# Transformer layer with gated convolution, latent attention and top-4 expert routing

A Trainium2 kernel in raw Bass, and a series of changes to it. Each change is traced through the code, then its result is given.

The kernel computes one layer for 256 tokens and 16 meta positions: a gated convolution and latent attention are mixed into `h1`, and then each token goes to 4 of 32 experts, whose blocks hold 64 slots each. Every engine runs its own instruction stream inside one block, and semaphores order the instructions of different engines. In the expert phase the sync queue streams weights into two gate-up buffers `gu` and one down buffer `dn`, while the tensor engine runs `gate_up`, `gather`, `turn`, `turn_act`, `down` and `scatter` for each block and keeps the totals in PSUM banks 0 to 3. Banks 4 to 7 are `G`, `U`, `X` and `Y`; the scalar and vector engines read them between the products. A last loop, with a trip count read at run time, handles experts that have more tokens than slots.

## The inputs

The reference program's inputs, by name, type and shape:

~~~text
x: float32 [1, 256, 1024]
meta_tokens: float32 [16, 1024]
attn_norm_w: float32 [1, 1024]
w_in: float32 [1, 1024, 3488]
conv_dw_w: float32 [1, 31, 512]
conv_dw_b: float32 [1, 512]
conv_ln_w: float32 [1, 512]
conv_ln_b: float32 [1, 512]
conv_pw2_w: float32 [1, 512, 1024]
q_a_norm_w: float32 [1, 256]
w_q_b: float32 [1, 256, 768]
kv_a_norm_w: float32 [1, 128]
w_kv_b: float32 [1, 128, 1024]
q_norm_w: float32 [1, 96]
k_norm_w: float32 [1, 96]
w_o_mla: float32 [1, 512, 1024]
gate_b: float32 [1, 2048]
w_out: float32 [1, 1024, 1024]
ffn_norm_w: float32 [1, 1024]
router_w: float32 [1, 1024, 32]
router_b: float32 [1, 32]
w_gate_up: float32 [1, 32, 1024, 2048]
b_gate_up: float32 [1, 32, 2048]
w_down: float32 [1, 32, 1024, 1024]
b_down: float32 [1, 32, 1024]
~~~

## The kernel

This version passes the check below. Parts that the changes do not touch are left out, as marked.

~~~python
from contextlib import ExitStack
import numpy as np
import concourse.bass as bass
from concourse import mybir
F32 = mybir.dt.float32
BF16 = mybir.dt.bfloat16
I32 = mybir.dt.int32
U32 = mybir.dt.uint32
ALU = mybir.AluOpType
ACT = mybir.ActivationFunctionType
AX_X = mybir.AxisListType.X
P = 128
D = 1024
KD = D // P
SEQ = 256
META = 16
L = SEQ + META
CONV = 512
CT = CONV // P
TAPS = 31
PAD = TAPS - 1 - META
H = 8
NOPE, ROPE, VD = 64, 32, 64
HD = NOPE + ROPE
QL = 256
KVL = 128
COL_Q = 2 * CONV
COL_KV = COL_Q + QL
COL_G = COL_KV + KVL + ROPE
E = 32
TOPK = 4
FF = 1024
SLOTS = 64
EXTRA = SEQ * TOPK // SLOTS
LIMIT, ALPHA = 7.0, 1.702
EPS = 1e-6
NEG = -1e30
SCALE = float(HD) ** -0.5
C_ID, C_ONE, C_TRI, C_MASK, C_IOTA, C_RK, C_RQ, C_END = 0, 128, 256, 384, 656, 912, 1008, 1072
R_ATTN, R_DWB, R_LNW, R_LNB, R_QA, R_KVA, R_GB, R_END = 0, 8, 12, 16, 20, 22, 23, 39
# ... lines 41 to 54 left out
def bank_plan():
    plan, turns = {}, [[] for _ in range(8)]
    def add(job, bank, release, value):
        plan[job] = (bank, len(turns[bank]), (release, value))
        turns[bank].append(job)
# ... lines 60 to 82 left out
    for j in range(4):
        add(("yc", j), [0, 1, 6, 7][j], "mix_ready", j + 1)
    for t in range(2):
        for c in range(2):
# ... lines 87 to 96 left out
def layer(nc, a, out):
    plan, turns = bank_plan()
    ctx = ExitStack()
    with ctx:
        named = {}
        def sem(name):
            named[name] = ctx.enter_context(nc.semaphore(name))
            return named[name]
        GU, DN, W = 16384, 8192, 12248
        arena = ctx.enter_context(nc.sbuf_tensor("arena", [P, 2 * GU + DN + W], F32))
        psum = ctx.enter_context(nc.psum_tensor("psum", [P, 8, 512], F32))
        def words(at, n):
            return arena[:, at:at + n]
        def grid(at, x, y):
            return words(at, x * y).rearrange("p (x y) -> p x y", x=x)
        A0, B0, D0, W0 = 0, GU, 2 * GU, 2 * GU + DN
        gu = [[words((A0, B0)[i] + 2048 * k, 2048) for k in range(KD)] for i in range(2)]
        dn = [grid(D0 + 2048 * i, 2, 1024) for i in range(4)]
        RING = 6
        win = [grid(A0 + 2048 * s, KD, 256) for s in range(RING)]
        at = A0 + 2048 * RING
        hnT = grid(at, KD, L); at += KD * L
        qnT = grid(at, 2, SEQ); at += 2 * SEQ
        ckvn = words(at, L); at += L
# ... lines 121 to 127 left out
        gT = grid(B0, 16, SEQ)
        mixT = grid(B0 + 4096, KD, SEQ)
        hc = grid(B0 + 6144, CT, PAD + L)
        sqc = grid(B0 + 6144, CT, SEQ)
# ... lines 132 to 135 left out
        xn = grid(B0 + 2048, 2, D)
        xnT = grid(B0 + 4096, KD, SEQ)
        rest = grid(B0 + 6144, 2, D)
        at = B0 + 8192
# ... lines 140 to 144 left out
        rows = grid(B0 + 8192, 2, P)
        wout = grid(B0 + 8192, KD, D)
        const = words(W0, C_END)
        at = W0 + C_END
# ... lines 149 to 151 left out
        WB = at
# ... lines 153 to 169 left out
        bdown = words(at, D)
        xe = [grid(at + 512 * i, KD, SLOTS) for i in range(2)]; at += 1024
        sT = [grid(at + 512 * i, 4, P) for i in range(2)]; at += 1024
        fnw = words(at, D)
        rwt = grid(at + D, KD, E)
        lgT = words(at + D + 256, SEQ)
        tk = words(at + D + 512, 512)
# ... lines 177 to 187 left out
        def cols(i, n):
            return small[:, i:i + n]
# ... lines 190 to 204 left out
        in_wout, in_res, in_router, in_bias = sem("in_wout"), sem("in_res"), sem("in_router"), sem("in_bias")
        in_gu = [[sem(f"in_gu{i}_{k}") for k in range(KD)] for i in range(2)]
        in_dn = [sem(f"in_dn{i}") for i in range(4)]
        for name in ("cols_clear pads_clear hcpad_clear bias_clear par_ready xss_ready xvar_ready xroot_ready xs_ready hn_ready "
                     "squares kpe_ready lvar_ready lroot_ready lat_ready csig_ready convin_ready v_ready "
                     "kraw_ready qraw_ready khvar_ready khroot_ready qhvar_ready qhroot_ready k_ready q_ready "
                     "kT_ready qT_ready max_ready exp_ready prob_ready probT_ready gT_ready oT_ready conv_ready "
                     "lncent_ready lnsq_ready lnvar_ready lnroot_ready lny_ready silu_ready ymix_ready mix_ready "
                     "h1_ready h1ss_ready h1var_ready h1root_ready xn_ready xnT_ready hi_ready rest_ready "
                     "mid_ready split_ready lgT_ready logits_ready top_ready exp4_ready mask_ready rank_ready "
                     "cnt_ready gate_ready gateT_ready front_done overflow_ready gu_done dn_done built gathered "
                     "xe_ready turned sT_ready g_ready a_step sg_ready act_ready aT_done aT_ready y_ready scattered "
                     "fin_act fin_dve stored").split():
            sem(name)
        S = type("Semaphores", (), named)
        block = ctx.enter_context(nc.Block())
        TR = [P, P, META]
# ... lines 222 to 228 left out
        def span(t):
            return META + P * (t + 1)
        @block.sync
        def _(sp):
# ... lines 233 to 260 left out
            sp.dma_start(pw2, a["conv_pw2_w"][0].rearrange("(k p) c -> p k c", p=P)).then_inc(in_pw2, 16)
            for i in range(10, len(pieces)):
                load_win(i)
            def load_gu(e, i, k):
                if isinstance(e, int):
                    src = weights_gu[e, k * P:(k + 1) * P, :]
                else:
                    src = weights_gu[bass.ds(e, 1), k * P:(k + 1) * P, :].rearrange("a p c -> (a p) c")
                sp.dma_start(gu[i][k], src).then_inc(in_gu[i][k], 16)
            def load_dn(e, i):
                src = weights_dn[e:e + 1] if isinstance(e, int) else weights_dn[bass.ds(e, 1)]
                src = src[:, 2 * i * P:(2 * i + 2) * P, :].rearrange("a (k p) c -> p (a k) c", p=P)
                sp.dma_start(dn[i], src).then_inc(in_dn[i], 16)
            for k in range(2, 6):
                sp.wait_ge(*piece_used["g", k])
                load_gu(0, 0, k)
            sp.wait_ge(S.oT_ready, 4)
            sp.dma_start(wout, a["w_out"][0].rearrange("(k p) c -> p k c", p=P)).then_inc(in_wout, 16)
            for t in range(2):
                sp.dma_start(xres[:, t, :], x[t * P:(t + 1) * P, :]).then_inc(in_res, 16)
            sp.dma_start(fnw, a["ffn_norm_w"][0].partition_broadcast(P)
                         ).then_inc(in_router, 16)
            sp.dma_start(rwt, a["router_w"][0].rearrange("(k p) e -> p k e", p=P)).then_inc(in_router, 16)
            for k in (0, 1, 6, 7):
                load_gu(0, 0, k)
            sp.wait_ge(S.mix_ready, 4)
            for i in range(4):
                load_dn(0, i)
            sp.wait_ge(S.h1_ready, 4)
            for k in range(4, 8):
                load_gu(1, 1, k)
            sp.wait_ge(S.front_done, 1)
            for k in range(4):
                load_gu(1, 1, k)
            def next_gu(n, u):
                for k in range(KD):
                    sp.wait_ge(S.gu_done, 8 * (n - 2) + (k + 1))
                    load_gu(n, u, k)
            def next_dn(n):
                for i in range(4):
                    sp.wait_ge(S.dn_done, 4 * (n - 1) + (i + 1))
                    load_dn(n, i)
            with sp.Fori(0, E // 2 - 2) as it:
                for u in range(2):
                    next_gu(2 * it + (2 + u), u)
                    next_dn(2 * it + (1 + u))
            next_gu(E - 2, 0)
            next_dn(E - 3)
            next_dn(E - 2)
            next_gu(E - 1, 1)
            next_dn(E - 1)
            sp.wait_ge(S.overflow_ready, 1)
            count = sp.value_load(ovni[0:1, :], min_val=0, max_val=EXTRA)
            with sp.If(count > 0):
                with sp.Fori(0, count) as j:
                    e = sp.value_load(ove[0:1, bass.ds(j, 1)], min_val=0, max_val=E - 1)
                    sp.wait_ge(S.gu_done, 8 * j + 8 * E)
                    for k in range(KD):
                        load_gu(e, 0, k)
                    sp.wait_ge(S.dn_done, 4 * j + 4 * E)
                    for i in range(4):
                        load_dn(e, i)
            for i in range(4):
                sp.wait_ge(S.fin_act if i < 2 else S.fin_dve, i % 2 + 1)
                sp.dma_start(out[0, (i // 2) * P:(i // 2 + 1) * P, (i % 2) * 512:(i % 2 + 1) * 512], ysb[:, i, :]
                             ).then_inc(S.stored, 16)
            sp.wait_ge(S.stored, 64)
        @block.gpsimd
        def _(pool):
            nc.gpsimd.memset(small, 1.0).then_inc(S.cols_clear, 1)
            for src, row, n in [("attn_norm_w", R_ATTN, 8), ("conv_dw_b", R_DWB, 4), ("conv_ln_w", R_LNW, 4),
                                ("conv_ln_b", R_LNB, 4), ("q_a_norm_w", R_QA, 2), ("kv_a_norm_w", R_KVA, 1),
                                ("gate_b", R_GB, 16)]:
                pool.dma_start(rows[row:row + n, 0, :], a[src][0].rearrange("(r c) -> r c", c=P)
                               ).then_inc(in_rows, 16)
            pool.dma_start(rows[0:TAPS * CT, 1, :], a["conv_dw_w"][0].rearrange("j (c p) -> (j c) p", p=P)
                           ).then_inc(in_rows, 16)
            pool.wait_ge(S.cols_clear, 1)
            with nc.allow_non_contiguous_dma(reason="one value a partition"):
                for to, src in [(knc, "k_norm_w"), (qnc, "q_norm_w")]:
                    pool.dma_start(to[0:NOPE, :], a[src][0, 0:NOPE].rearrange("(p a) -> p a", a=1)
                                   ).then_inc(in_cols, 16)
                pool.dma_start(rbc[0:E, :], a["router_b"][0].rearrange("(p a) -> p a", a=1)).then_inc(in_cols, 16)
            for to, src in [(knr, "k_norm_w"), (qnr, "q_norm_w")]:
                pool.dma_start(to, a[src][0, NOPE:HD].partition_broadcast(P)
# ... lines 346 to 360 left out
        def _(pe):
            mm = nc.tensor.matmul
            def fill(job):
                bank, turn, _ = plan[job]
                if turn:
                    release, value = plan[turns[bank][turn - 1]][2]
                    pe.wait_ge(named[release], value)
                return psum[:, bank, :]
            def filled(job, ins):
                ins.then_inc(bank_full[plan[job][0]], 1)
# ... lines 371 to 387 left out
            def project(b, piece, c0, m, n0, n):
                slot, value = piece_at[piece]
                pe.wait_ge(in_win[slot], value)
                for k in range(KD):
                    last = mm(b, win[slot][:, k, c0:c0 + m], hnT[:, k, n0:n0 + n], start=(k == 0),
                              stop=(k == KD - 1))
                return last
            filled("ckv", project(fill("ckv")[:, 0:L], "kv", 0, P, 0, L))
# ... lines 396 to 400 left out
            def conv_tile(j):
                filled(("ca", j), project(fill(("ca", j))[:, 0:L], ("c", j), 0, P, 0, L))
                filled(("cg", j), project(fill(("cg", j))[:, 0:L], ("c", j), P, P, 0, L))
# ... lines 404 to 434 left out
            conv_tile(3)
            pe.wait_ge(S.k_ready, 1)
            for t in range(3):
                r = TR[t]
# ... lines 439 to 453 left out
            def scores(s):
                h, t = s // 2, s % 2
                filled(("s", s), mm(fill(("s", s))[:, 0:span(t)], qT[0:HD, h, t * P:(t + 1) * P],
                                    kT[0:HD, h, 0:span(t)], start=True, stop=True))
# ... lines 458 to 485 left out
            def mixer(job, w, act_t):
                b = fill(job)
                for i in range(2):
                    m = 2 * job[1] + i
                    for k in range(4):
                        last = mm(b[:, i * SEQ:(i + 1) * SEQ], w[:, k, m * P:(m + 1) * P], act_t[:, k, :],
                                  start=(k == 0), stop=(k == 3))
                filled(job, last)
# ... lines 494 to 508 left out
            held = {(t, c): fill(("ho", t, c)) for t in range(2) for c in range(2)}
            for k in range(KD):
                pe.wait_ge(S.mix_ready, k // 2 + 1)
                for t in range(2):
                    for c in range(2):
                        last = mm(held[t, c], mixT[:, k, t * P:(t + 1) * P], wout[:, k, c * 512:(c + 1) * 512],
                                  start=(k == 0), stop=(k == KD - 1))
                        if k == KD - 1:
                            filled(("ho", t, c), last)
            for t in range(2):
# ... lines 519 to 527 left out
            b = fill("lgt")[0:E, 0:SEQ]
            for k in range(KD):
                last = mm(b, rwt[:, k, :], xnT[:, k, :], start=(k == 0), stop=(k == KD - 1))
            filled("lgt", last)
            pe.wait_ge(S.lgT_ready, 1)
# ... lines 533 to 538 left out
            mm(b[:, 0:E], tri, maskt[:, 0, :], start=True, stop=True)
            mm(b[:, E:2 * E], tri, maskt[:, 1, :], start=True, stop=False)
            filled("rank", mm(b[:, E:2 * E], ones, maskt[:, 0, :], start=False, stop=True))
            b = fill("cnt")
            mm(b[:, 0:E], ones, maskt[:, 0, :], start=True, stop=False)
            filled("cnt", mm(b[:, 0:E], ones, maskt[:, 1, :], start=False, stop=True))
            pe.wait_ge(S.gate_ready, 1)
            b = fill("gt")
            for t in range(2):
                last = nc.tensor.transpose(b[0:E, t * P:(t + 1) * P], gate[:, t, :], ident)
            filled("gt", last)
            def total(t, c):
                return psum[:, 2 * t + c, :]
            for bank in range(4):
                release, value = plan[turns[bank][-1]][2]
                pe.wait_ge(named[release], value)
            for t in range(2):
                for c in range(2):
                    mm(total(t, c), ident, h1[:, t, c * 512:(c + 1) * 512], start=True, stop=False,
                       skip_group_check=True)
            pe.wait_ge(S.gateT_ready, 1)
            pe.wait_ge(in_bias, 32)
            pe.wait_ge(S.split_ready, 2)
            for t in range(2):
                for c in range(2):
                    last = mm(total(t, c), lgT[0:E, t * P:(t + 1) * P], bdown[0:E, c * 512:(c + 1) * 512],
                              start=False, stop=False, skip_group_check=True)
            last.then_inc(S.front_done, 1)
            for bank in range(4, 8):
                release, value = plan[turns[bank][-1]][2]
                pe.wait_ge(named[release], value)
            G, U, X, Y = (psum[:, bank, :] for bank in range(4, 8))
            def gather(n, i):
                pe.wait_ge(S.built, n + 1)
                if not isinstance(n, int) or n:
                    pe.wait_ge(S.sT_ready, n)
                for k in range(KD):
                    for t in range(2):
                        for part in range(3):
                            last = mm(X[:, k * SLOTS:(k + 1) * SLOTS], xn3[:, t, part, k * P:(k + 1) * P],
                                      ph[i][:, t, :], start=(t == 0 and part == 0), stop=(t == 1 and part == 2))
                last.then_inc(S.gathered, 1)
            def turn(n, i):
                pe.wait_ge(S.xe_ready, n + 1)
                for c in range(2):
                    for t in range(2):
                        j = 2 * c + t
                        last = nc.tensor.transpose(X[:, j * P:(j + 1) * P], wp[i][:, t, 64 - 64 * c:192 - 64 * c],
                                                   ident)
                last.then_inc(S.turned, 1)
            def gate_up(n, i, loads):
                pe.wait_ge(S.xe_ready, n + 1)
                for half in range(2):
                    for o, b in ((0, G), (FF, U)):
                        mm(b[64 * half:64 * half + 64, :], pick[i],
                           biasgu[:, o + half * 512:o + half * 512 + 512], start=True, stop=False)
                for k in range(KD):
                    pe.wait_ge(in_gu[i][k], loads)
                    for o, b in ((0, G), (FF, U)):
                        for half in range(2):
                            last = mm(b[64 * half:64 * half + 64, :], xe[i][:, k, :],
                                      gu[i][k][:, o + half * 512:o + half * 512 + 512], start=False,
                                      stop=(k == KD - 1))
                    last.then_inc(S.gu_done, 1)
            def turn_act(n):
                pe.wait_ge(S.act_ready, n + 1)
                for c in range(4):
                    last = nc.tensor.transpose(Y[:, c * P:(c + 1) * P], a_s[:, c * P:(c + 1) * P], ident)
                last.then_inc(S.aT_done, 1)
            def down(n, loads):
                pe.wait_ge(S.aT_ready, n + 1)
                for i in range(4):
                    pe.wait_ge(in_dn[i], loads)
                    for u in range(2):
                        k = 2 * i + u
                        for c in range(2):
                            last = mm(Y[64 * c:64 * c + 64, :], aT[:, k % 4, 64 * (k // 4):64 * (k // 4) + 64],
                                      dn[i][:, u, c * 512:(c + 1) * 512], start=(k == 0), stop=(k == KD - 1))
                    last.then_inc(S.dn_done, 1)
            def scatter(n, i):
                pe.wait_ge(S.y_ready, n + 1)
                for t in range(2):
                    for c in range(2):
                        last = mm(total(t, c), sT[i][:, 2 * c + t, :], y_s, start=False, stop=False,
                                  skip_group_check=True)
                last.then_inc(S.scattered, 1)
            def item(n, i, gu_loads, dn_loads, first=False, final=False):
                gate_up(n, i, gu_loads)
                if not final:
                    gather(n + 1, 1 - i)
                if not first:
                    scatter(n - 1, 1 - i)
                if not final:
                    turn(n + 1, 1 - i)
                turn_act(n)
                down(n, dn_loads)
            gather(0, 0)
            turn(0, 0)
            item(0, 0, 16, 16, first=True)
            with pe.Fori(0, E // 2 - 1) as it:
                item(2 * it + 1, 1, 16 * it + 16, 32 * it + 32)
                item(2 * it + 2, 0, 16 * it + 32, 32 * it + 48)
            item(E - 1, 1, 16 * (E // 2), 16 * E, final=True)
            scatter(E - 1, 1)
            pe.wait_ge(S.overflow_ready, 1)
            count = pe.value_load(ovni[0:1, :], min_val=0, max_val=EXTRA)
            with pe.If(count > 0):
                with pe.Fori(0, count) as j:
                    n = j + E
                    gather(n, 0)
                    turn(n, 0)
                    gate_up(n, 0, 16 * j + 16 * (E // 2 + 1))
                    turn_act(n)
                    down(n, 16 * j + 16 * (E + 1))
                    scatter(n, 0)
        @block.scalar
        def _(act):
            f = nc.scalar.activation
            def full(job):
                bank, turn, _ = plan[job]
                act.wait_ge(bank_full[bank], turn + 1)
                return psum[:, bank, :]
            act.wait_ge(S.cols_clear, 1)
            for t in range(3):
                act.wait_ge(in_x[t], 32 if t == 0 else 16)
                if t:
                    act.wait_ge(S.xss_ready, t)
                r = TR[t]
                f(junk[0:r, :], xpos[0:r, t, :], ACT.Square, accum_out=ssx[0:r, t:t + 1]).then_inc(S.xss_ready, 1)
            act.wait_ge(S.xvar_ready, 1)
            f(rsx, ssx, ACT.Sqrt).then_inc(S.xroot_ready, 1)
            b = full("par")
            nc.scalar.copy(par, b[:, 0:R_END])
            nc.scalar.copy(dw, b[:, 128:128 + TAPS * CT]).then_inc(S.par_ready, 1)
            b = full("ckv")
            nc.scalar.copy(ckvn, b[:, 0:L])
            f(sqk, b[:, 0:L], ACT.Square).then_inc(S.squares, 1)
            nc.scalar.copy(kpeT[0:ROPE, :], full("kpe")[0:ROPE, 0:L]).then_inc(S.kpe_ready, 1)
            b = full("q").rearrange("p (j n) -> p j n", j=2)
            nc.scalar.copy(qnT, b)
            f(sqq, b, ACT.Square).then_inc(S.squares, 1)
            def conv_gate(j):
                if j >= 2:
                    act.wait_ge(S.convin_ready, j - 1)
                f(sig[:, j % 2, :], full(("cg", j))[:, 0:L], ACT.Sigmoid).then_inc(S.csig_ready, 1)
            conv_gate(0)
            act.wait_ge(S.lvar_ready, 1)
            f(rsb, rsb, ACT.Sqrt).then_inc(S.lroot_ready, 1)
            act.wait_ge(S.lvar_ready, 2)
            f(rsb2, rsb2, ACT.Sqrt).then_inc(S.lroot_ready, 1)
            conv_gate(1)
            act.wait_ge(S.pads_clear, 2)
            for t in range(3):
                for c in range(2):
                    b = full(("kvb", t, c))[0:TR[t], :].rearrange("p (h d) -> p h d", h=4)
                    kv_heads = kk[0:TR[t], t, :].rearrange("p (h d) -> p h d", h=H)[:, 4 * c:4 * c + 4, :]
                    v_heads = v[0:TR[t], t, :].rearrange("p (h d) -> p h d", h=H)[:, 4 * c:4 * c + 4, :]
                    nc.scalar.copy(kv_heads[:, :, 0:NOPE], b[:, :, 0:NOPE])
                    nc.scalar.copy(v_heads, b[:, :, NOPE:NOPE + VD]).then_inc(S.v_ready, 1)
            b = full("kpet")
            for t in range(3):
# ... lines 700 to 758 left out
            X, Y = psum[:, 6, :], psum[:, 7, :]
            def rows_out(n, i):
                act.wait_ge(S.gathered, n + 1)
                nc.scalar.copy(xe[i], X.rearrange("p (k s) -> p k s", k=KD)).then_inc(S.xe_ready, 1)
            def turned_out(n, i):
                act.wait_ge(S.turned, n + 1)
                nc.scalar.copy(sT[i], X.rearrange("p (j s) -> p j s", j=4)).then_inc(S.sT_ready, 1)
            def sigmoid(n):
                act.wait_ge(S.g_ready, n + 1)
                f(sg, g_s, ACT.Sigmoid, scale=ALPHA).then_inc(S.sg_ready, 1)
            def act_out(n):
                act.wait_ge(S.aT_done, n + 1)
                nc.scalar.copy(aT, Y.rearrange("p (c s) -> p c s", c=4)).then_inc(S.aT_ready, 1)
            def result_out(n):
                act.wait_ge(S.dn_done, 4 * n + 4)
                nc.scalar.copy(y_s, Y).then_inc(S.y_ready, 1)
            def item(n, i, final=False):
                if not final:
                    rows_out(n + 1, 1 - i)
                sigmoid(n)
                if not final:
                    turned_out(n + 1, 1 - i)
                act_out(n)
                result_out(n)
            rows_out(0, 0)
            turned_out(0, 0)
            item(0, 0)
            with act.Fori(0, E // 2 - 1) as it:
                item(2 * it + 1, 1)
                item(2 * it + 2, 0)
            item(E - 1, 1, final=True)
            act.wait_ge(S.overflow_ready, 1)
            count = act.value_load(ovni[0:1, :], min_val=0, max_val=EXTRA)
            with act.If(count > 0):
                with act.Fori(0, count) as j:
                    n = j + E
                    rows_out(n, 0)
# ... lines 796 to 803 left out
        def _(dve):
            chain = [0]
            tt, ts, stt = nc.vector.tensor_tensor, nc.vector.tensor_scalar, nc.vector.scalar_tensor_tensor
            def link(ins):
                chain[0] += 1
                ins.then_inc(dve_step, 1)
                dve.wait_ge(dve_step, chain[0])
            def full(job):
                bank, turn, _ = plan[job]
                dve.wait_ge(bank_full[bank], turn + 1)
                return psum[:, bank, :]
            dve.wait_ge(S.xss_ready, 3)
            ts(ssx, ssx, 1.0 / D, EPS, ALU.mult, ALU.add).then_inc(S.xvar_ready, 1)
            dve.wait_ge(S.xroot_ready, 1)
# ... lines 818 to 829 left out
            def conv_in(j):
                b = full(("ca", j))
                dve.wait_ge(S.csig_ready, j + 1)
                tt(hc[:, j, PAD:], b[:, 0:L], sig[:, j % 2, :], ALU.mult).then_inc(S.convin_ready, 1)
# ... lines 834 to 862 left out
            conv_taps(12)
            conv_in(2)
            dve.wait_ge(in_cols, 80)
            def head_norm(y, tiles, ss, var_ready, root_ready, nr, rope, done):
                heads = y.rearrange("p t (h d) -> p (t h) d", d=HD)
                n = tiles * H
                sq = tmp[:, 0:n * HD].rearrange("p (g d) -> p g d", d=HD)
                link(tt(sq, heads, heads, ALU.mult))
                link(nc.vector.tensor_reduce(ss, sq, AX_X, ALU.add))
                ts(ss, ss, 1.0 / HD, EPS, ALU.mult, ALU.add).then_inc(var_ready, 1)
                conv_taps(2)
                dve.wait_ge(root_ready, 1)
                link(nc.vector.reciprocal(ss, ss))
                link(tt(heads, heads, ss.unsqueeze(2).to_broadcast([P, n, HD]), ALU.mult))
                turn_part = heads[:, :, NOPE:HD]
                link(tt(turn_part, turn_part, nr.unsqueeze(1).to_broadcast([P, n, ROPE]), ALU.mult))
                half = ROPE // 2
                y4 = y.rearrange("p t (h d) -> p t h d", d=HD)
                lo, hi = y4[:, :, :, NOPE:NOPE + half], y4[:, :, :, NOPE + half:HD]
                angles = const[:, rope:rope + ROPE * tiles].rearrange("p (t c) -> p t c", t=tiles)
                cos = angles[:, :, 0:half].unsqueeze(2).to_broadcast([P, tiles, H, half])
                sin = angles[:, :, half:ROPE].unsqueeze(2).to_broadcast([P, tiles, H, half])
                part = [tmp[:, i * n * half:(i + 1) * n * half].rearrange("p (t h d) -> p t h d", t=tiles, h=H)
                        for i in range(4)]
                tt(part[0], lo, cos, ALU.mult)
                tt(part[1], hi, sin, ALU.mult)
                tt(part[2], hi, cos, ALU.mult)
                link(tt(part[3], lo, sin, ALU.mult))
                tt(lo, part[0], part[1], ALU.subtract)
                tt(hi, part[2], part[3], ALU.add).then_inc(done, 1)
            dve.wait_ge(S.kraw_ready, 1)
            head_norm(kk, 3, hs, S.khvar_ready, S.khroot_ready, knr, C_RK, S.k_ready)
            conv_in(3)
            dve.wait_ge(S.qraw_ready, 4)
            dve.wait_ge(S.k_ready, 1)
            head_norm(q, 2, hsq, S.qhvar_ready, S.qhroot_ready, qnr, C_RQ, S.q_ready)
            for t in range(2):
                for c in range(2):
                    ts(qT[0:HD, 4 * c:4 * c + 4, t * P:(t + 1) * P],
                       full(("qt", t, c))[0:HD, :].rearrange("p (h j) -> p h j", h=4), qnc[0:HD, :], None,
                       ALU.mult).then_inc(S.qT_ready, 1)
            for s in range(2 * H):
                t = s % 2
                b = full(("s", s))
                first = C_MASK + (P if t == 0 else 0)
                link(nc.vector.tensor_tensor_reduce(sm[:, t, 0:span(t)], b[:, 0:span(t)],
                                                    const[:, first:first + span(t)], 1.0, 4 * NEG, ALU.add, ALU.max,
                                                    mx[:, t:t + 1]))
                ts(nmx[:, t:t + 1], mx[:, t:t + 1], -SCALE, None, ALU.mult).then_inc(S.max_ready, 1)
                conv_taps(3)
                dve.wait_ge(S.exp_ready, s + 1)
                link(nc.vector.reciprocal(prs[:, t:t + 1], psm[:, t:t + 1]))
                ts(prob[:, t, 0:span(t)], prob[:, t, 0:span(t)], prs[:, t:t + 1], None, ALU.mult
                   ).then_inc(S.prob_ready, 1)
                conv_taps(5)
            conv_taps(len(taps))
            mean_sum = full("lnmu")[:, 0:SEQ].unsqueeze(1).to_broadcast([P, CT, SEQ])
            dve.wait_ge(S.conv_ready, 1)
            stt(acc, mean_sum, -1.0 / CONV, acc, ALU.mult, ALU.add).then_inc(S.lncent_ready, 1)
            def attention_mix(j):
                b = full(("ym", j)).rearrange("p (i n) -> p i n", i=2)
                dve.wait_ge(S.gT_ready, 2 * H)
                tt(mixT[:, 2 * j:2 * j + 2, :], b, gT[:, 8 + 2 * j:10 + 2 * j, :], ALU.mult
                   ).then_inc(S.ymix_ready, 1)
            attention_mix(0)
            attention_mix(1)
            ts(rsb2, full("lnvar")[:, 0:SEQ], 1.0 / CONV, EPS, ALU.mult, ALU.add).then_inc(S.lnvar_ready, 1)
            dve.wait_ge(S.lnroot_ready, 1)
            link(nc.vector.reciprocal(rsb2, rsb2))
            tt(acc, acc, rsb2.unsqueeze(1).to_broadcast([P, CT, SEQ]), ALU.mult).then_inc(S.lny_ready, 1)
            attention_mix(2)
            attention_mix(3)
            dve.wait_ge(S.ymix_ready, 4)
            for j in range(4):
                b = full(("yc", j)).rearrange("p (i n) -> p i n", i=2)
                if j:
                    dve.wait_ge(S.mix_ready, j)
                link(tt(half_mix, b, gT[:, 2 * j:2 * j + 2, :], ALU.mult))
                tt(mixT[:, 2 * j:2 * j + 2, :], mixT[:, 2 * j:2 * j + 2, :], half_mix, ALU.add
                   ).then_inc(S.mix_ready, 1)
            dve.wait_ge(in_res, 32)
            for t in range(2):
                for c in range(2):
                    tt(h1[:, t, c * 512:(c + 1) * 512], full(("ho", t, c)), xres[:, t, c * 512:(c + 1) * 512],
                       ALU.add).then_inc(S.h1_ready, 1)
            dve.wait_ge(S.h1ss_ready, 2)
            ts(ssh, ssh, 1.0 / D, EPS, ALU.mult, ALU.add).then_inc(S.h1var_ready, 1)
            dve.wait_ge(S.h1root_ready, 1)
            link(nc.vector.reciprocal(rsh, rsh))
            dve.wait_ge(in_router, 32)
            for t in range(2):
                stt(xn[:, t, :], h1[:, t, :], rsh[:, t:t + 1], fnw, ALU.mult, ALU.mult).then_inc(S.xn_ready, 1)
            nc.vector.memset(biasgu, 0.0).then_inc(S.bias_clear, 1)
            nc.vector.memset(wp[0], 0.0)
            nc.vector.memset(wp[1], 0.0)
            for t in range(2):
                dve.wait_ge(S.hi_ready, t + 1)
                tt(rest[:, t, :], xn[:, t, :], xn3[:, t, 0, :], ALU.subtract).then_inc(S.rest_ready, 1)
            logits = tk[:, 8:72].rearrange("p (t e) -> p t e", t=2)
            link(nc.vector.tensor_copy(logits, full("lg")[:, 0:2 * E].rearrange("p (t e) -> p t e", t=2)))
            v8 = tk[:, 72:88].rearrange("p (t e) -> p t e", t=2)
            i8 = tk[:, 88:104].bitcast(U32).rearrange("p (t e) -> p t e", t=2)
            f8 = tk[:, 104:120].rearrange("p (t e) -> p t e", t=2)
            e4 = tk[:, 0:8].rearrange("p (t e) -> p t e", t=2)
            sum4, inv4 = tk[:, 120:122], tk[:, 122:124]
            hot = tk[:, 128:384].rearrange("p (t k e) -> p t k e", t=2, k=TOPK)
            for t in range(2):
                last = nc.vector.max(v8[:, t, :], logits[:, t, :])
            last.then_inc(S.logits_ready, 1)
            dve.wait_ge(S.logits_ready, 1)
            tt(e4, v8[:, :, 0:TOPK], v8[:, :, 0:1].to_broadcast([P, 2, TOPK]), ALU.subtract).then_inc(S.top_ready, 1)
# ... lines 974 to 1001 left out
            G, U = psum[:, 4, :], psum[:, 5, :]
            def build(e, i, base):
                numbers = iota[:, 0:SLOTS] if isinstance(base, int) else iota[:, bass.ds(base, SLOTS)]
                col = slice(e, e + 1) if isinstance(e, int) else bass.ds(e, 1)
                for t in range(2):
                    ts(ph[i][:, t, :], numbers, rankp[:, t, col], None, ALU.is_equal)
                    ts(wp[i][:, t, SLOTS:2 * SLOTS], numbers, rankp[:, t, col], gate[:, t, col], ALU.is_equal,
                       ALU.mult)
                nc.vector.tensor_copy(pick[i], ident[:, col].to_broadcast([P, SLOTS])).then_inc(S.built, 1)
            def activations(n):
                dve.wait_ge(S.gu_done, 8 * n + 8)
                ts(g_s, G, LIMIT, None, ALU.min).then_inc(S.g_ready, 1)
                ts(a_s, U, LIMIT, -LIMIT, ALU.min, ALU.max).then_inc(S.a_step, 1)
                dve.wait_ge(S.g_ready, n + 1)
                dve.wait_ge(S.a_step, 2 * n + 1)
                stt(a_s, a_s, 1.0, g_s, ALU.add, ALU.mult).then_inc(S.a_step, 1)
                dve.wait_ge(S.a_step, 2 * n + 2)
                dve.wait_ge(S.sg_ready, n + 1)
                tt(a_s, a_s, sg, ALU.mult).then_inc(S.act_ready, 1)
# ... lines 1021 to 1045 left out
            activations(0)
            with dve.Fori(0, E // 2 - 1) as it:
                build(2 * it + 2, 0, 0)
                activations(2 * it + 1)
                build(2 * it + 3, 1, 0)
                activations(2 * it + 2)
            activations(E - 1)
            dve.wait_ge(S.overflow_ready, 1)
            count = dve.value_load(ovni[0:1, :], min_val=0, max_val=EXTRA)
            with dve.If(count > 0):
                with dve.Fori(0, count) as j:
                    e = dve.value_load(ove[0:1, bass.ds(j, 1)], min_val=0, max_val=E - 1)
                    base = dve.value_load(ovb[0:1, bass.ds(j, 1)], min_val=0, max_val=256 - SLOTS)
# ... lines 1059 to 1063 left out
_INS = ["x", "meta_tokens", "attn_norm_w", "w_in", "conv_dw_w", "conv_dw_b", "conv_ln_w", "conv_ln_b", "conv_pw2_w",
        "q_a_norm_w", "w_q_b", "kv_a_norm_w", "w_kv_b", "q_norm_w", "k_norm_w", "w_o_mla", "gate_b", "w_out",
        "ffn_norm_w", "router_w", "router_b", "w_gate_up", "b_gate_up", "w_down", "b_down"]
def kernel(**inputs):
    import concourse.bacc as bacc
    from concourse.bass_utils import run_bass_kernel_spmd
    nc = bacc.Bacc("TRN2", target_bir_lowering=False, num_devices=1)
    arrays = {f"in_{name}": np.ascontiguousarray(inputs[name]) for name in _INS}
    arrays["in_const"] = constants()
    args = {name[3:]: nc.dram_tensor(name, v.shape, mybir.dt.from_np(v.dtype), kind="ExternalInput").ap()
            for name, v in arrays.items()}
    out = nc.dram_tensor("out_y", (1, SEQ, D), F32, kind="ExternalOutput").ap()
    layer(nc, args, out)
    r = run_bass_kernel_spmd(nc, [arrays], core_ids=[0])
    return r.results[0]["out_y"]
~~~

## The check

Each version is built for the chip and then run in the instruction-level simulator with its race detector on. The run must end, and the outputs must be finite and agree with the reference within bounds. A version can fail by a data race (a PSUM bank conflict among them), a semaphore race, a deadlock, NaN or inf, wrong values, a read of memory that it has not written, or a refusal by the build. The simulator fills memory that was never written with NaN and refuses most reads of bytes that still belong to an earlier tile.

## Change 1, to the kernel above

~~~diff
--- before.py
+++ after.py
@@ -292,23 +292,18 @@
             sp.wait_ge(S.front_done, 1)
             for k in range(4):
                 load_gu(1, 1, k)
-            def next_gu(n, u):
-                for k in range(KD):
-                    sp.wait_ge(S.gu_done, 8 * (n - 2) + (k + 1))
-                    load_gu(n, u, k)
-            def next_dn(n):
-                for i in range(4):
-                    sp.wait_ge(S.dn_done, 4 * (n - 1) + (i + 1))
-                    load_dn(n, i)
-            with sp.Fori(0, E // 2 - 2) as it:
+            with sp.Fori(0, E // 2 - 1) as it:
                 for u in range(2):
-                    next_gu(2 * it + (2 + u), u)
-                    next_dn(2 * it + (1 + u))
-            next_gu(E - 2, 0)
-            next_dn(E - 3)
-            next_dn(E - 2)
-            next_gu(E - 1, 1)
-            next_dn(E - 1)
+                    n = 2 * it + (2 + u)
+                    for i in range(4):
+                        sp.wait_ge(S.dn_done, 4 * (2 * it + u) + (i + 1))
+                        load_dn(n - 1, i)
+                    for k in range(KD):
+                        sp.wait_ge(S.gu_done, 8 * (2 * it + u) + (k + 1))
+                        load_gu(n, u, k)
+            for i in range(4):
+                sp.wait_ge(S.dn_done, 4 * (E - 2) + i + 1)
+                load_dn(E - 1, i)
             sp.wait_ge(S.overflow_ready, 1)
             count = sp.value_load(ovni[0:1, :], min_val=0, max_val=EXTRA)
             with sp.If(count > 0):
@@ -894,7 +889,6 @@
             head_norm(kk, 3, hs, S.khvar_ready, S.khroot_ready, knr, C_RK, S.k_ready)
             conv_in(3)
             dve.wait_ge(S.qraw_ready, 4)
-            dve.wait_ge(S.k_ready, 1)
             head_norm(q, 2, hsq, S.qhvar_ready, S.qhroot_ready, qnr, C_RQ, S.q_ready)
             for t in range(2):
                 for c in range(2):
~~~

The change folds the weight prefetch on the sync queue into one loop that loads each down block before the gate-up block, and removes the vector engine's `k_ready` wait before the second `head_norm`. Two things are to be checked: whether every `load_dn` and `load_gu` waits for the last reader of its buffer without a circular wait, and whether the second `head_norm` writes `tmp` only after the first has read it.

With `n = 2 * it + (2 + u)`, the threshold `4 * (2 * it + u) + (i + 1)` is `4 * (n - 2) + i + 1`: `down(n - 2)` has finished with `dn[i]`. The `gu_done` threshold likewise names step `k` of `gate_up(n - 2)`, the last reader of `gu[u][k]`. Both use weights fetched by earlier passes or by the first loads, and `gate_up(n - 2)` stands before `down(n - 2)`, so no circle forms.

In the first `head_norm`, `n` is 24 and `half` is 16. The four `part` slices are 384 columns each and fill columns 0 to 1535 of `tmp`. `tt(lo, part[0], part[1], ALU.subtract)` raises nothing, and the `hi` addition raises only `done`, here `k_ready`. In the second call `n` is 16, so `sq` is 16 * 96 = 1536 columns: the same ones.

Between them the vector engine waits on a bank, on `csig_ready` and on `qraw_ready`; its last `dve_step` wait stops at `part[3]`. The write of `sq` is therefore unordered against the subtraction's read of `tmp`, a data race.

Verdict: it fails with a data race.

Result: the version failed with a data race.

~~~text
RaceCondition: Single-core race (core 0)
WRITE(arena) without proper synchronization with prior op READ(arena) which is DVE instruction #45, but this WRITE is only synchronized with DVE instructions through #44.
Prior Instruction I-2416 : DVE TensorTensor wait:S[dve_step]>=23 out=[dt.float32@arena_set+26176:[[53208, 128], [96, 24], [1, 16]]] in=[dt.float32@arena_set+49395:[[53208, 128], [1, 384]], dt.float32@arena_set+49779:[[53208, 128], [1, 384]]] op=AluOpType.subtract 
Current Instruction I-2422 : DVE TensorTensor wait:S[qraw_ready]>=4 out=[dt.float32@arena_set+49395:[[53208, 128], [1, 1536]]] in=[dt.float32@arena_set+24576:[[53208, 128], [1, 1536]], dt.float32@arena_set+24576:[[53208, 128], [1, 1536]]] op=AluOpType.mult  update:S[dve_step]++1
~~~

## Change 2, to the kernel above

~~~diff
--- before.py
+++ after.py
@@ -292,23 +292,18 @@
             sp.wait_ge(S.front_done, 1)
             for k in range(4):
                 load_gu(1, 1, k)
-            def next_gu(n, u):
-                for k in range(KD):
-                    sp.wait_ge(S.gu_done, 8 * (n - 2) + (k + 1))
-                    load_gu(n, u, k)
-            def next_dn(n):
-                for i in range(4):
-                    sp.wait_ge(S.dn_done, 4 * (n - 1) + (i + 1))
-                    load_dn(n, i)
-            with sp.Fori(0, E // 2 - 2) as it:
+            with sp.Fori(0, E // 2 - 1) as it:
                 for u in range(2):
-                    next_gu(2 * it + (2 + u), u)
-                    next_dn(2 * it + (1 + u))
-            next_gu(E - 2, 0)
-            next_dn(E - 3)
-            next_dn(E - 2)
-            next_gu(E - 1, 1)
-            next_dn(E - 1)
+                    n = 2 * it + (2 + u)
+                    for i in range(4):
+                        sp.wait_ge(S.dn_done, 4 * (2 * it + u) + (i + 1))
+                        load_dn(n - 1, i)
+                    for k in range(KD):
+                        sp.wait_ge(S.gu_done, 8 * (2 * it + u) + (k + 1))
+                        load_gu(n, u, k)
+            for i in range(4):
+                sp.wait_ge(S.dn_done, 4 * (E - 2) + i + 1)
+                load_dn(E - 1, i)
             sp.wait_ge(S.overflow_ready, 1)
             count = sp.value_load(ovni[0:1, :], min_val=0, max_val=EXTRA)
             with sp.If(count > 0):
@@ -570,8 +565,7 @@
             G, U, X, Y = (psum[:, bank, :] for bank in range(4, 8))
             def gather(n, i):
                 pe.wait_ge(S.built, n + 1)
-                if not isinstance(n, int) or n:
-                    pe.wait_ge(S.sT_ready, n)
+                pe.wait_ge(S.sT_ready, n)
                 for k in range(KD):
                     for t in range(2):
                         for part in range(3):
@@ -661,8 +655,6 @@
             act.wait_ge(S.cols_clear, 1)
             for t in range(3):
                 act.wait_ge(in_x[t], 32 if t == 0 else 16)
-                if t:
-                    act.wait_ge(S.xss_ready, t)
                 r = TR[t]
                 f(junk[0:r, :], xpos[0:r, t, :], ACT.Square, accum_out=ssx[0:r, t:t + 1]).then_inc(S.xss_ready, 1)
             act.wait_ge(S.xvar_ready, 1)
~~~

The change reorders the prefetch loop to load down blocks first, makes the `sT_ready` wait in `gather` unconditional, and drops the `xss_ready` wait between the scalar engine's squares. Two things are to be checked: whether successive `Square` writes to `junk` are ordered without that wait, and whether the `dn_done` and `gu_done` waits in the new order can all be met and protect `dn` and `gu`.

`TR = [P, P, META]`, so the first two `Square` activations both write all 128 rows of `junk` and the third writes 16 of them. Before the second one the scalar engine waits only for `in_x[1]` at 16, which reports an input tile. The first activation raises `xss_ready`, and the vector engine's `dve.wait_ge(S.xss_ready, 3)` stands on another queue. Position on the scalar queue gives the order of issue and does not show that the first write is complete when the second starts, so the second write to `junk` meets the first with nothing between them. The sums go to separate columns of `ssx`, and no printed line reads `junk`; the rule broken is the race detector's.

In the prefetch loop, `2 * it + u` is `n - 2`. `load_dn(n - 1, i)` follows step `i` of `down(n - 2)`, and `load_gu(n, u, k)` follows step `k` of `gate_up(n - 2)`, which the tensor engine issues before that `down`. Both thresholds can be met and both buffers are protected. `gather(0, 0)` waits for `sT_ready` at 0, which holds from the start. The version fails by the race on `junk`.

Verdict: it fails with a data race.

Result: the version failed with a data race.

~~~text
RaceCondition: Single-core race (core 0)
WRITE(arena) without proper synchronization with prior op WRITE(arena) which is Activation instruction #1, but this WRITE is only synchronized with Activation instructions through #0.
Prior Instruction I-1988 : ACT Activation wait:S[in_x0]>=32 out=[dt.float32@arena_set+20480:[[53208, 128], [1, 1024]], dt.float32@arena_set+42195:[[53208, 128], [1, 1]]] in=[dt.float32@arena_set+16384:[[53208, 128], [1, 1024]], 0, 1, 0] func=ActivationFunctionType.Square  update:S[xss_ready]++1
Current Instruction I-1990 : ACT Activation wait:S[in_x1]>=16 out=[dt.float32@arena_set+20480:[[53208, 128], [1, 1024]], dt.float32@arena_set+42196:[[53208, 128], [1, 1]]] in=[dt.float32@arena_set+17408:[[53208, 128], [1, 1024]], 0, 1, 0] func=ActivationFunctionType.Square  update:S[xss_ready]++1
~~~

## Change 3, to the kernel above

This one passes the check and is taken as given; a later change starts from it.

~~~diff
--- before.py
+++ after.py
@@ -570,8 +570,7 @@
             G, U, X, Y = (psum[:, bank, :] for bank in range(4, 8))
             def gather(n, i):
                 pe.wait_ge(S.built, n + 1)
-                if not isinstance(n, int) or n:
-                    pe.wait_ge(S.sT_ready, n)
+                pe.wait_ge(S.sT_ready, n)
                 for k in range(KD):
                     for t in range(2):
                         for part in range(3):
~~~

## Change 4, to the kernel above

~~~diff
--- before.py
+++ after.py
@@ -292,23 +292,18 @@
             sp.wait_ge(S.front_done, 1)
             for k in range(4):
                 load_gu(1, 1, k)
-            def next_gu(n, u):
-                for k in range(KD):
-                    sp.wait_ge(S.gu_done, 8 * (n - 2) + (k + 1))
-                    load_gu(n, u, k)
-            def next_dn(n):
-                for i in range(4):
-                    sp.wait_ge(S.dn_done, 4 * (n - 1) + (i + 1))
-                    load_dn(n, i)
-            with sp.Fori(0, E // 2 - 2) as it:
+            with sp.Fori(0, E // 2 - 1) as it:
                 for u in range(2):
-                    next_gu(2 * it + (2 + u), u)
-                    next_dn(2 * it + (1 + u))
-            next_gu(E - 2, 0)
-            next_dn(E - 3)
-            next_dn(E - 2)
-            next_gu(E - 1, 1)
-            next_dn(E - 1)
+                    n = 2 * it + (2 + u)
+                    for k in range(KD):
+                        sp.wait_ge(S.gu_done, 8 * (2 * it + u) + (k + 1))
+                        load_gu(n, u, k)
+                    for i in range(4):
+                        sp.wait_ge(S.dn_done, 4 * (2 * it + u) + (i + 1))
+                        load_dn(n - 1, i)
+            for i in range(4):
+                sp.wait_ge(S.dn_done, 4 * (E - 2) + i + 1)
+                load_dn(E - 1, i)
             sp.wait_ge(S.overflow_ready, 1)
             count = sp.value_load(ovni[0:1, :], min_val=0, max_val=EXTRA)
             with sp.If(count > 0):
~~~

The change replaces `next_gu`, `next_dn` and the unrolled tail with one loop of `E // 2 - 1` passes, followed by the last block's down loads. Two things are to be checked: whether the `gu_done` and `dn_done` thresholds name the last reader of each buffer on every pass, and whether the loop and its tail load every expert once, in an order that the tensor engine's waits allow.

In the loop `2 * it + u` equals `n - 2`. `gate_up` raises `gu_done` 8 times per block, each time on the last product that reads `gu[i][k]`, so `8 * (n - 2) + (k + 1)` says that block `n - 2` has finished with slice `k`. That block used the same buffer, since `n` and `n - 2` have equal parity. `down` raises `dn_done` 4 times per block, and `4 * (n - 2) + (i + 1)` says that `down(n - 2)` has left `dn[i]` before block `n - 1` lands there. Both thresholds name the last reader.

`E // 2 - 1` is 15 passes of two, so `n` runs from 2 to 31. Gate-up weights 2 to 31 join the preloaded 0 and 1; down weights 1 to 30 join block 0, and the tail adds 31 after `down(30)`. Each `gu` slice gets 16 loads, matching the last wait of `16 * (E // 2)`, and each `dn` slice gets 32, matching `16 * E`. Pass `n` waits for `gate_up(n - 2)` and `down(n - 2)`, which need only weights fetched before that pass, so nothing waits in a circle.

Verdict: it passes the check.

Result: the version passed the check.

## Change 5, on top of change 4

~~~diff
--- before.py
+++ after.py
@@ -295,12 +295,12 @@
             with sp.Fori(0, E // 2 - 1) as it:
                 for u in range(2):
                     n = 2 * it + (2 + u)
+                    for i in range(4):
+                        sp.wait_ge(S.dn_done, 4 * (2 * it + u) + (i + 1))
+                        load_dn(n - 1, i)
                     for k in range(KD):
                         sp.wait_ge(S.gu_done, 8 * (2 * it + u) + (k + 1))
                         load_gu(n, u, k)
-                    for i in range(4):
-                        sp.wait_ge(S.dn_done, 4 * (2 * it + u) + (i + 1))
-                        load_dn(n - 1, i)
             for i in range(4):
                 sp.wait_ge(S.dn_done, 4 * (E - 2) + i + 1)
                 load_dn(E - 1, i)
@@ -565,8 +565,7 @@
             G, U, X, Y = (psum[:, bank, :] for bank in range(4, 8))
             def gather(n, i):
                 pe.wait_ge(S.built, n + 1)
-                if not isinstance(n, int) or n:
-                    pe.wait_ge(S.sT_ready, n)
+                pe.wait_ge(S.sT_ready, n)
                 for k in range(KD):
                     for t in range(2):
                         for part in range(3):
@@ -930,8 +929,6 @@
             dve.wait_ge(S.ymix_ready, 4)
             for j in range(4):
                 b = full(("yc", j)).rearrange("p (i n) -> p i n", i=2)
-                if j:
-                    dve.wait_ge(S.mix_ready, j)
                 link(tt(half_mix, b, gT[:, 2 * j:2 * j + 2, :], ALU.mult))
                 tt(mixT[:, 2 * j:2 * j + 2, :], mixT[:, 2 * j:2 * j + 2, :], half_mix, ALU.add
                    ).then_inc(S.mix_ready, 1)
~~~

The change moves the down loads ahead of the gate-up loads in each pass, makes the `sT_ready` wait in `gather` unconditional, and removes the vector engine's `mix_ready` wait from the mixing loop. Two things are to be checked: whether the loads in their new order leave no circular wait on `dn_done` and `gu_done`, and whether each write of `half_mix` is ordered after the preceding pass's read of it.

Pass `n` first waits for `4 * (n - 2) + (i + 1)` on `dn_done`. `down(n - 2)` needs down block `n - 2`, fetched in the preceding pass or preloaded, and the gate-up weights of `n - 2`, which are older still. `gate_up(n - 2)` is issued before that `down`, so its `gu_done` counts follow without any new load. There is no circle, and each threshold names the last reader of its buffer.

In the mixing loop, `link(tt(half_mix, b, ...))` writes `half_mix`, and the addition into `mixT` reads it and raises only `mix_ready`. `link` waits on `dve_step`, which the addition does not raise. In pass 1 the multiply waits for the bank of `("yc", 1)`. The four `yc` jobs sit in banks 0, 1, 6 and 7, and `mix_ready` at 1 releases bank 0, not bank 1, so a full bank 1 does not report the first addition.

On the Trainium skill's page "VectorE: DVE Perf Modes", an instruction that is not held can start before earlier ones have finished. The multiply overwrites `half_mix` with no wait behind the addition's read, a data race.

Verdict: it fails with a data race.

Result: the version failed with a data race.

~~~text
RaceCondition: Single-core race (core 0)
WRITE(arena) without proper synchronization with prior op READ(arena) which is DVE instruction #263, but this WRITE is only synchronized with DVE instructions through #262.
Prior Instruction I-2823 : DVE TensorTensor wait:S[dve_step]>=172 out=[dt.float32@arena_set+20480:[[53208, 128], [1, 512]]] in=[dt.float32@arena_set+20480:[[53208, 128], [1, 512]], dt.float32@arena_set+22528:[[53208, 128], [1, 512]]] op=AluOpType.add  update:S[mix_ready]++1
Current Instruction I-2825 : DVE TensorTensor wait:S[bank_full1]>=8 out=[dt.float32@arena_set+22528:[[53208, 128], [1, 512]]] in=[dt.float32@psum_set+512:[[4096, 128], [1, 512]], dt.float32@arena_set+16896:[[53208, 128], [1, 512]]] op=AluOpType.mult  update:S[dve_step]++1
~~~

## Change 6, on top of change 3

~~~diff
--- before.py
+++ after.py
@@ -893,7 +893,6 @@
             head_norm(kk, 3, hs, S.khvar_ready, S.khroot_ready, knr, C_RK, S.k_ready)
             conv_in(3)
             dve.wait_ge(S.qraw_ready, 4)
-            dve.wait_ge(S.k_ready, 1)
             head_norm(q, 2, hsq, S.qhvar_ready, S.qhroot_ready, qnr, C_RQ, S.q_ready)
             for t in range(2):
                 for c in range(2):
~~~

The change removes the vector engine's wait on `k_ready` between the `head_norm` call for `kk` and the one for `q`. Two things are to be checked: whether the last reads of `tmp` in the first `head_norm` are ordered before the second call's first write to it, and whether every reader of the normalized `kk` still waits on `k_ready` by itself.

For `kk` the call has `tiles` 3, so `n` is 24 and `half` is 16: `part[0]` to `part[3]` take 384 columns of `tmp` each, 0 to 1535. The last `link` waits for the product in `part[3]`. After it, `tt(lo, part[0], part[1], ALU.subtract)` reads two slices without raising a semaphore, and the `hi` addition reads the other two and raises `k_ready`. For `q`, `n` is 16 and `sq` is `tmp[:, 0:n * HD]`, 1536 columns, exactly the four slices.

What the vector engine meets in between is `conv_in(3)`, with waits on a bank and on `csig_ready`, and then `dve.wait_ge(S.qraw_ready, 4)`. `conv_tile(3)`, which fills the banks behind the first two, stands before the tensor engine's own `k_ready` wait, and `qraw_ready` reports the raw `q`. None counts the closing pair, so the squaring into `sq` overwrites `part[0]` and `part[1]` unordered with the subtraction.

As to `kk`, `pe.wait_ge(S.k_ready, 1)` still stands ahead of the tensor engine's loop over its three tiles, and the second call works on `q`. The fault is the race on `tmp`.

Verdict: it fails with a data race.

Result: the version failed with a data race.

~~~text
RaceCondition: Single-core race (core 0)
WRITE(arena) without proper synchronization with prior op READ(arena) which is DVE instruction #45, but this WRITE is only synchronized with DVE instructions through #44.
Prior Instruction I-2465 : DVE TensorTensor wait:S[dve_step]>=23 out=[dt.float32@arena_set+26176:[[53208, 128], [96, 24], [1, 16]]] in=[dt.float32@arena_set+49395:[[53208, 128], [1, 384]], dt.float32@arena_set+49779:[[53208, 128], [1, 384]]] op=AluOpType.subtract 
Current Instruction I-2471 : DVE TensorTensor wait:S[qraw_ready]>=4 out=[dt.float32@arena_set+49395:[[53208, 128], [1, 1536]]] in=[dt.float32@arena_set+24576:[[53208, 128], [1, 1536]], dt.float32@arena_set+24576:[[53208, 128], [1, 1536]]] op=AluOpType.mult  update:S[dve_step]++1
~~~

## Change 7, to the kernel above

~~~diff
--- before.py
+++ after.py
@@ -661,8 +661,6 @@
             act.wait_ge(S.cols_clear, 1)
             for t in range(3):
                 act.wait_ge(in_x[t], 32 if t == 0 else 16)
-                if t:
-                    act.wait_ge(S.xss_ready, t)
                 r = TR[t]
                 f(junk[0:r, :], xpos[0:r, t, :], ACT.Square, accum_out=ssx[0:r, t:t + 1]).then_inc(S.xss_ready, 1)
             act.wait_ge(S.xvar_ready, 1)
~~~

The change removes the scalar engine's wait on `xss_ready` between the three `Square` activations, which share `junk` as output and accumulate into separate columns of `ssx`. Two things are to be checked: whether the successive writes to `junk` are ordered without a semaphore between them, and whether `xss_ready` at 3 still tells the vector engine that all three columns of `ssx` are written.

Each pass runs `f(junk[0:r, :], xpos[0:r, t, :], ACT.Square, ...)`. With `TR = [P, P, META]`, passes 0 and 1 cover the same 128 rows of `junk` and pass 2 covers 16 of them. The wait left in pass 1 is `in_x[1]` at 16, which reports that tile's input. Pass 0 reports its completion on `xss_ready`, and the scalar engine no longer waits for that count before it writes again.

The queue is in order, yet on the Trainium skill's page "ScalarE: Activation LUTs" back-to-back activations overlap by about 93 ns, so issue order does not finish the first write. Pass 1 writes `junk` with no wait behind pass 0's write. The sums go to separate columns of `ssx`, and no printed line reads `junk`; the race detector's rule is what breaks.

Three activations raise `xss_ready` by 1 each, and `dve.wait_ge(S.xss_ready, 3)` needs all three. The vector engine therefore still reads `ssx` only after columns 0, 1 and 2 are written. That place holds; the race is on `junk`.

Verdict: it fails with a data race.

Result: the version failed with a data race.

~~~text
RaceCondition: Single-core race (core 0)
WRITE(arena) without proper synchronization with prior op WRITE(arena) which is Activation instruction #1, but this WRITE is only synchronized with Activation instructions through #0.
Prior Instruction I-2035 : ACT Activation wait:S[in_x0]>=32 out=[dt.float32@arena_set+20480:[[53208, 128], [1, 1024]], dt.float32@arena_set+42195:[[53208, 128], [1, 1]]] in=[dt.float32@arena_set+16384:[[53208, 128], [1, 1024]], 0, 1, 0] func=ActivationFunctionType.Square  update:S[xss_ready]++1
Current Instruction I-2037 : ACT Activation wait:S[in_x1]>=16 out=[dt.float32@arena_set+20480:[[53208, 128], [1, 1024]], dt.float32@arena_set+42196:[[53208, 128], [1, 1]]] in=[dt.float32@arena_set+17408:[[53208, 128], [1, 1024]], 0, 1, 0] func=ActivationFunctionType.Square  update:S[xss_ready]++1
~~~
